# A change to a kernel

A Trainium2 kernel in Tile. Each change is traced through the code before it is run; then its result is given, and at the end why.

## The inputs

From the reference program:

~~~python
D_MODEL = 1024
BATCH = 1
SEQ = 2048
DEPTH = 2
GRID_W = 64
NA_HEADS = 8
NA_HEAD_DIM = 64
NA_WIN_ROWS = 8
NA_WIN_COLS = 16
NA_QBLOCK = 16
NA_KBLOCK = NA_QBLOCK + NA_WIN_COLS
WIDTH_A = NA_HEADS * NA_HEAD_DIM
GLA_HEADS = 4
GLA_DK = 64
GLA_DV = 128
GLA_RANK = 16
GLA_GATE_NORM = 16.0
WIDTH_B = GLA_HEADS * GLA_DV
HGRN_HEADS = 4
HGRN_DIM = 128
WIDTH_C = HGRN_HEADS * HGRN_DIM
SSD_HEADS = 8
SSD_HEAD_DIM = 64
SSD_GROUPS = 2
SSD_STATE = 128
SSD_CONV = 4
SSD_CHUNK = 64
WIDTH_D = SSD_HEADS * SSD_HEAD_DIM
SSD_CONV_CH = WIDTH_D + 2 * SSD_GROUPS * SSD_STATE
CONV_PAD = (SSD_CONV // 2, (SSD_CONV - 1) // 2)
REC_CHUNK = 16
N_EVEN = (DEPTH + 1) // 2
N_ODD = DEPTH // 2
EVEN_SPLITS = (WIDTH_A, WIDTH_A, WIDTH_A, WIDTH_A, GLA_HEADS * GLA_DK, GLA_HEADS * GLA_DK, WIDTH_B, WIDTH_B, GLA_RANK, GLA_RANK)
ODD_SPLITS = (WIDTH_C, WIDTH_C, WIDTH_C, WIDTH_C, WIDTH_C, WIDTH_D, SSD_CONV_CH, SSD_HEADS, SSD_HEADS)
DEEPNORM_ALPHA = (2 * DEPTH) ** 0.25
~~~

The reference program's inputs, by name, type and shape:

~~~text
x: float32 [1, 2048, 1024]
c: float32 [1, 1024]
ada_w: float32 [2, 1024, 3072]
ada_b: float32 [2, 3072]
ln_g: float32 [2, 1024]
ln_b: float32 [2, 1024]
e_w_in: float32 [1, 1024, 3616]
e_rpb: float32 [1, 8, 15, 31]
e_gla_w_up: float32 [1, 2, 16, 256]
e_gla_b: float32 [1, 2, 256]
e_gla_norm_g: float32 [1, 128]
e_w_out: float32 [1, 1024, 1024]
o_w_in: float32 [1, 1024, 4112]
hgrn_lb: float32 [2, 512]
o_hgrn_norm_g: float32 [1, 128]
o_conv_w: float32 [1, 4, 1024]
o_conv_b: float32 [1, 1024]
o_dt_bias: float32 [1, 2, 8]
o_a_log: float32 [1, 2, 8]
o_d_skip: float32 [1, 8]
o_ssm_norm_g: float32 [1, 512]
o_w_out: float32 [1, 1024, 1024]
~~~

## The kernel

This version passes the check below. Parts that the changes do not touch are left out, as marked.

~~~python
import math
from contextlib import ExitStack
import numpy as np
import concourse.bass as bass
import concourse.tile as tile
from concourse import mybir
from concourse._compat import with_exitstack
F32 = mybir.dt.float32
F32R = mybir.dt.float32r
I32 = mybir.dt.int32
AF = mybir.ActivationFunctionType
ALU = mybir.AluOpType
AX = mybir.AxisListType
PSUM = bass.MemoryType.PSUM
DRAM = bass.MemoryType.DRAM
P = 128
S = 2048
D = 1024
ND = D // P
NT = S // P
NG = S // 512
ALPHA = 4.0 ** 0.25
class Env:
    pass
# ... lines 25 to 73 left out
def gate_row(e, pool, tags, bank, gcol):
# ... lines 75 to 79 left out
    gate = pool.tile([P, D], F32, name="gate", tag=gtag, bufs=gbufs)
# ... lines 81 to 86 left out
class InProj:
    def __init__(self, e, x_dram, cols, w_flat, hp, wpools, sp, ps):
        self.e, self.x, self.cols, self.w = e, x_dram, cols, w_flat
        self.hp, self.wpools, self.sp, self.ps = hp, wpools, sp, ps
        self.hH, self.hL = [None, None], [None, None]
        self.turnw = 0
    def turned(self, half, g, d0, bank=None, xt=None):
        e, nc = self.e, self.e.nc
        r0 = half * HALF + g * 512
        if xt is None:
            xt = self.wpools[0].tile([P, 4, 2 * P], F32, name="xt", tag="wraw", bufs=e.raw_bufs)
        nc.sync.dma_start(xt, self.x[r0:r0 + 512, d0 * P:(d0 + 2) * P].rearrange("(t p) c -> p t c", p=P))
        pts = []
        for k in range(2):
            pt = bank("pt") if bank else self.ps.tile([P, 512], F32, name="pt", tag="o", bufs=e.o_bufs)
            for i in range(4):
                nc.tensor.transpose(pt[:, i * P:(i + 1) * P], xt[:, i, k * P:(k + 1) * P], e.ident)
            pts.append(pt)
        return pts
    def modulated(self, g, d, pt, act=False):
        e, nc, cols = self.e, self.e.nc, self.cols
        if d == 0:
            self.hH[g] = self.hp.tile([P, ND, 512], F32R, name="hH", tag=f"hH{g}")
            self.hL[g] = self.hp.tile([P, ND, 512], F32R, name="hL", tag=f"hL{g}")
        hH, hL = self.hH[g], self.hL[g]
        hf = self.sp.tile([P, 512], F32, name="hf", tag="st", bufs=e.st_bufs)
        if act:
            nc.scalar.activation(hf, pt, AF.Identity, bias=cols[:, d:d + 1], scale=cols[:, 8 + d:9 + d])
        else:
            nc.vector.tensor_scalar(hf, pt, cols[:, 8 + d:9 + d], cols[:, d:d + 1], ALU.mult, ALU.add)
        nc.scalar.copy(hH[:, d, :], hf)
        (nc.vector if d % 2 and not act else nc.gpsimd).tensor_sub(hL[:, d, :], hf, hH[:, d, :].bitcast(F32))
    def build(self, half, g, xtile=None, bank=None):
        for d0 in range(0, ND, 2):
            for k, pt in enumerate(self.turned(half, g, d0, bank=bank, xt=xtile and xtile(d0 // 2))):
                self.modulated(g, d0 + k, pt)
            yield
    def load(self, u):
        h, l, parts = self.loading(u)
        run(parts)
        return h, l
    def loading(self, u):
        e, nc, n = self.e, self.e.nc, u["n"]
        wp = self.wpools[self.turnw]
        self.turnw ^= 1
        h = wp.tile([P, ND * n], F32R, name="wh", tag="wh", bufs=1)
        l = wp.tile([P, ND * n], F32R, name="wl", tag="wl", bufs=1)
        def parts():
            src = self.w[u["w0"]:u["w0"] + P * ND * n].rearrange("(p x) -> p x", p=P)
            m = ND * n // 2
            for j in range(2):
                raw = self.wpools[0].tile([P, m], F32, name="wraw", tag="wraw", bufs=e.raw_bufs)
                sl = slice(j * m, (j + 1) * m)
                nc.sync.dma_start(raw, src[:, sl])
                nc.scalar.copy(h[:, sl], raw)
# ... lines 142 to 148 stand in the diff
        sl = slice(i * P, (i + 1) * P)
        for d in range(ND):
            if u["kind"] == "ch":
                ops = ((wh[:, d, sl], hH[:, d, :]), (wh[:, d, sl], hL[:, d, :]), (wl[:, d, sl], hH[:, d, :]))
                oo = o
            else:
                ops = ((hH[:, d, sl], wh[:, d, :]), (hH[:, d, sl], wl[:, d, :]), (hL[:, d, sl], wh[:, d, :]))
# ... lines 156 to 169 stand in the diff
            run(self.blocks(u, w, half, g))
    def start(self, u0, u1, tile, pbank, ada):
        e, nc = self.e, self.e.nc
        w = [[self.wpools[x].tile([P, ND, 256], F32R, name=nm, tag=nm, bufs=1) for nm in ("wh", "wl")] for x in range(2)]
        os = [[pbank("o" + u["name"]) for _ in range(2)] for u in (u0, u1)]
        more = self.build(0, 1, lambda n: tile([P, 4, 2 * P], "xt%d" % n))
        for p in range(ND // 2):
            ds = slice(2 * p, 2 * p + 2)
            pts = self.turned(0, 0, 2 * p, pbank, tile([P, 4, 2 * P], "xt"))
            with e.tc.high_priority(offset=100):
                ada(p)
            raw = tile([P, 2, 2, 256], "w0")
            for x, u in enumerate((u0, u1)):
                src = self.w[u["w0"]:u["w0"] + P * ND * 256].rearrange("(p d n) -> p d n", p=P, d=ND)
                nc.sync.dma_start(raw[:, x], src[:, ds])
                nc.scalar.copy(w[x][0][:, ds], raw[:, x])
                nc.gpsimd.tensor_sub(w[x][1][:, ds], raw[:, x], w[x][0][:, ds].bitcast(F32))
            for k, pt in enumerate(pts):
                self.modulated(0, 2 * p + k, pt, True)
            if p == ND // 2 - 1:
                next(more)
                next(more)
            for d in range(2 * p, 2 * p + 2):
                hH, hL = self.hH[0][:, d, :], self.hL[0][:, d, :]
                for x in range(2):
                    wh, wl = w[x]
                    for i in range(2):
                        sl = slice(i * P, (i + 1) * P)
                        for m, (a, b) in enumerate(((wh[:, d, sl], hH), (wh[:, d, sl], hL), (wl[:, d, sl], hH))):
                            nc.tensor.matmul(os[x][i], a, b, start=d == 0 and m == 0, stop=d == ND - 1 and m == 2)
        run(more)
        for x, u in enumerate((u0, u1)):
            for i in range(2):
                u["evac"](self, i, 0, os[x][i])
        yield
        for x, u in enumerate((u0, u1)):
            run(self.blocks(u, w[x], 0, 1))
        yield
    def turn(self, t0, t1, half, u0, u1, nxt, xtile, bank):
        w0, w1 = self.load(t0), self.load(t1)
        run(self.blocks(t0, w0, half, 0))
        run(self.blocks(t1, w1, half, 0))
        mix(self.build(nxt, 0, xtile, bank), self.blocks(t0, w0, half, 1))
        w0 = self.load(u0)
        run(self.blocks(t1, w1, half, 1))
        w1 = self.load(u1)
        mix(self.build(nxt, 1, xtile, bank), self.blocks(u0, w0, nxt, 0))
        run(self.blocks(u1, w1, nxt, 0))
        run(self.blocks(u0, w0, nxt, 1))
        run(self.blocks(u1, w1, nxt, 1))
# ... lines 220 to 225 stand in the diff
        for g in list(gs):
            if next(g, gs) is gs:
                gs.remove(g)
def ch_evac(e, dsts, funcs, scales, order=None):
    nc = e.nc
    def evac(ip, b, t0, o):
        st = ip.sp.tile([P, 512], F32, name="st", tag="st", bufs=e.st_bufs)
        so = st
        if order == "q":
            so = st.rearrange("p (n r c) -> p r n c", n=4, c=16)
            o = o.rearrange("p (r n c) -> p r n c", n=4, c=16)
        elif order == "k":
            so = st.rearrange("p (b c r) -> p b r c", b=2, r=4)
# ... lines 239 to 244 left out
        else:
            nc.scalar.activation(so, o, funcs[b], scale=scales[b])
        nc.sync.dma_start(dsts[b][:, t0:t0 + 512], st)
    return evac
def tok_evac(e, dst, n, func=AF.Copy, extra=None, tiles=False):
    nc, pair = e.nc, []
    def evac(ip, t0, o):
        k = t0 // P % 2
        if k == 0:
            pair[:] = [ip.sp.tile([P, 2, 256], F32, name="st", tag="st", bufs=e.st_bufs)]
        st = pair[0][:, k]
        if func == AF.Copy and k:
            nc.vector.tensor_copy(st, o[:, :256])
        elif func == AF.Silu and e.silu_by_sigmoid:
            nc.scalar.activation(st, o[:, :256], AF.Sigmoid)
            nc.vector.tensor_tensor(st, st, o[:, :256], ALU.mult)
        else:
            nc.scalar.activation(st, o[:, :256], func)
        if tiles:
            t1 = t0 - k * P
            nc.sync.dma_start(dst[t1:t1 + 2 * P, :].rearrange("(c r) n -> r c n", r=4)[2 * k:2 * k + 2], st)
        elif k:
            nc.sync.dma_start(dst[t0 - P:t0 + P, :].rearrange("(k p) c -> p k c", p=P), pair[0])
        if extra is not None:
            extra(ip, t0, o[:, 256:n])
    return evac
CH = 128
SC = 4
SW = SC * CH
NSEG = S // SW
def view(t, off, dims, p0=0, p1=P):
    a = t[p0:p1]
    return bass.AP(tensor=a.tensor, offset=a.offset + off, ap=[list(a.ap[0])] + [list(d) for d in dims])
class Rec:
    def __init__(self, e, pool, ps, heads, gcol, diag_scale, cd, name):
        self.e, self.pool, self.ps, self.heads, self.gcol = e, pool, ps, heads, gcol
        self.diag_scale, self.name, self.cd, self.od = diag_scale, name, cd, 1 - cd
        dr = e.dram
        self.opart = [[dr.tile([P, SW], F32, name=f"op{name}_{h}_{s}") for s in range(NSEG)] for h in range(len(heads))]
        self.qu = [dr.tile([P, 2, SW], F32, name=f"qu{name}_{s}") for s in range(NSEG)]
        self.deco = e.const.tile([P, NSEG * SC], F32, name=f"decb{name}")
        self.ca = None
        self.cb = None
    def bank(self, name):
        return self.ps.tile([P, 512], F32, name=name, tag="rg", bufs=self.e.rg_bufs)
    def blocks(self, lhs, rhs):
        nc = self.e.nc
        self.e.turn ^= 1
        pts = [self.ps.tile([P, SC, 32], F32, name="fine", tag=f"rf{hi}{self.e.turn}", bufs=1)
               for hi in range(len(self.heads))]
        for c in range(SC):
            for hi, (p0, k, *_r) in enumerate(self.heads):
                for b in range(4):
                    col = c * CH + b * 32
                    nc.tensor.matmul(pts[hi][b * 32:(b + 1) * 32, c, :], lhs(p0, k, col, b), rhs(p0, k, col, b),
                                     start=True, stop=True, tile_position=(p0, b * 32))
        return pts
    def pass_a(self, sg, prepared, v_load, par):
        e, nc, pool, heads = self.e, self.e.nc, self.pool, self.heads
# ... lines 304 to 306 left out
        T = pool.tile([P, 2 * SW], F32, name="T", tag=f"T{par}", bufs=1)
        S32 = pool.tile([P, nh, SC, 32], F32, name="S32", tag=f"S32{par}", bufs=1)
        Sf = pool.tile([P, nh, SC, CH], F32, name="Sf", tag=f"Sf{par}", bufs=1)
        pt = self.blocks(lambda p0, k, col, b: q[p0:p0 + k, col:col + 32],
                         lambda p0, k, col, b: kd[p0:p0 + k, col:col + 32])
        for hi in range(nh):
            nc.scalar.activation(S32[:, hi], pt[hi], AF.Copy, scale=self.diag_scale)
        tcur, toff, nb, tnext = F, 0, SW, 0
        for lev in range(7):
# ... lines 316 to 344 left out
            else:
                pts = [self.bank("l64")[:, :SC * 64].rearrange("p (c i) -> p c i", c=SC) for _ in heads]
# ... lines 347 to 368 left out
            tcur, toff, nb = T, tnext, n2
# ... lines 370 to 373 left out
        KT = pool.tile([P, 2, SC, CH], F32, name="KT", tag="KT", bufs=e.kt_bufs)
# ... lines 375 to 396 left out
        before = self.scan(pool, "stw", e.stw_bufs, "ca", cd, lambda c: T[:, toff + (1 - cd) * SC + c:][:, :1],
                           lambda c: pus[cd][:, c, :])
# ... lines 399 to 408 left out
        for hi, po in enumerate(pos):
            oo = pool.tile([P, SW], F32, name="oo", tag="uo", bufs=e.oo_bufs)
            nc.scalar.copy(oo, po.rearrange("p c v -> p (c v)"))
            nc.sync.dma_start(self.opart[hi][sg], oo)
    def scan(self, pool, tag, bufs, ctag, d, dec, u):
# ... lines 414 to 416 left out
        order = list(range(SC)) if d == 0 else list(range(SC - 1, -1, -1))
        st = [getattr(self, ctag)] + [stw[:, x, :] for x in range(SC - 1)] + [nxt]
        before = {}
# ... lines 420 to 437 left out
        before = rc.scan((tags[x]["stwb"][2:] or [pool])[0], *tags[x]["stwb"][:2], "cb", rc.od, lambda c: rc.deco[:, sg * SC + c:sg * SC + c + 1],
                         lambda c: qu[:, 1, c, :])
        mine = []
        for hi, (p0, k, gate, y) in enumerate(rc.heads):
# ... lines 442 to 465 left out
        py = bank("pyb")
# ... lines 467 to 470 left out
def hgrn_prep(e, pool, q_d, z_d, lb, ub):
    nc = e.nc
    def prep(sg):
        cs = slice(sg * SW, (sg + 1) * SW)
        q = pool.tile([P, SW], F32, name="q", tag="q", bufs=1)
        nc.sync.dma_start(q, q_d[:, cs])
        F = pool.tile([P, 2 * SW], F32, name="F", tag="F", bufs=2)
# ... lines 478 to 483 left out
        nc.scalar.activation(Kp, Kp, AF.Sigmoid, scale=-1.0)
# ... lines 485 to 491 left out
def gla_prep(e, pool, bank, q_d, k_d, lr_d, wup, bcol):
    nc = e.nc
    def prep(sg):
        cs = slice(sg * SW, (sg + 1) * SW)
        q = pool.tile([P, SW], F32, name="q", tag="q", bufs=2)
        nc.sync.dma_start(q, q_d[:, cs])
        F = pool.tile([P, 2 * SW], F32, name="F", tag="F", bufs=2)
# ... lines 499 to 510 left out
        for d in range(2):
            nc.tensor.matmul(pzs[d], wup[32 * d:32 * d + 16], lr[32 * d:32 * d + 16], start=True, stop=True,
                             tile_position=(32 * d, 0))
        for d in range(2):
            o = (1 - d) * SW
            pz = pzs[d]
            nc.vector.tensor_scalar(m[:, o:o + SW], pz, bcol[:, d:d + 1], 0.0, ALU.add, ALU.min)
            nc.scalar.activation(F[:, o:o + SW], pz, AF.Abs, bias=bcol[:, d:d + 1])
        nc.scalar.activation(F, F, AF.Exp, scale=-1.0)
        nc.scalar.activation(F, F, AF.Ln, bias=1.0)
        nc.gpsimd.tensor_tensor(m, m, F, ALU.subtract)
        nc.scalar.activation(F, m, AF.Exp, scale=1.0 / 16.0)
        nc.vector.tensor_tensor(Q.rearrange("p (a b) -> p a b", a=2), F.rearrange("p (a b) -> p a b", a=2),
                                q.unsqueeze(1).broadcast_to([P, 2, SW]), ALU.mult)
        return q, F, Q, Kp, kd
    return prep
def v_loader(e, pool, v_d, n):
    nc = e.nc
    def v_load(sg):
        v = pool.tile([P, SC, n], F32, name="v", tag="v", bufs=e.v_bufs)
        nc.sync.dma_start(v, v_d[sg * SW:(sg + 1) * SW, :].rearrange("(c p) n -> p c n", p=P))
        return v
    return v_load
NA_R0 = (0, 4, 12, 20)
NA_NR = (12, 16, 16, 12)
NA_RT = (0, 1, 1, 2)
NA_C0 = (0, 8, 24, 40)
NA_W = (24, 32, 32, 24)
NA_CT = (0, 1, 1, 2)
NA_TOFF = {}
_o = 0
for _rt, _nr in ((0, 12), (1, 16), (2, 12)):
    for _ct, _w in ((0, 24), (1, 32), (2, 24)):
        NA_TOFF[_rt, _ct] = _o
        _o += _nr * _w
NA_TAB = _o
def na_index():
    idx = np.full((P, NA_TAB), -1, np.int64)
    for rg in (0, 1, 3):
        for n in (0, 1, 3):
            off = NA_TOFF[NA_RT[rg], NA_CT[n]]
            for qi in range(P):
                r, c = 8 * rg + qi // 16, 16 * n + qi % 16
                rs = min(max(r - 4, 0), 24)
                cs = min(max(c - 8, 0), 48)
                for kr in range(rs, rs + 8):
                    for kc in range(cs, cs + 16):
# ... lines 558 to 640 stand in the diff
        for c in range(ND):
            raw = pool.tile([P, D], F32, name="woraw", tag=tag, bufs=2)
            nc.sync.dma_start(raw, w_dram[c * P:(c + 1) * P, :])
            nc.vector.tensor_tensor(raw, raw, gate, ALU.mult)
            nc.scalar.copy(wH[c], raw)
            nc.gpsimd.tensor_sub(wL[c], raw, wH[c].bitcast(F32))
    return w
def gated_ahead(e, pool, tag, w_dram, gate, name):
    nc = e.nc
    wd = e.dram.tile([P, ND, D], F32, name=f"wo{name}")
    for c in range(ND):
        raw = pool.tile([P, D], F32, name="woraw", tag=tag, bufs=2)
        nc.sync.dma_start(raw, w_dram[c * P:(c + 1) * P, :])
        nc.vector.tensor_tensor(raw, raw, gate, ALU.mult)
        nc.sync.dma_start(wd[:, c], raw)
    def w(wH, wL):
        for c in range(ND):
            raw = wL[c].bitcast(F32)
            nc.sync.dma_start(raw, wd[:, c])
            nc.scalar.copy(wH[c], raw)
            (nc.vector if c % 2 else nc.gpsimd).tensor_sub(wL[c], raw, wH[c].bitcast(F32))
    return w
class OutProj:
    def __init__(self, e, pool, wtile, lntile, bank, w, lng_d, lnb_d, y_d, x_d, out_d):
        nc = e.nc
        self.e, self.pool, self.bank = e, pool, bank
        self.y, self.x, self.out = y_d, x_d, out_d
        ws = [[wtile(x, h) for x in range(2)] for h in range(2)]
        self.wH, self.wL = ([ws[c // 4][x][:, c % 4] for c in range(ND)] for x in range(2))
        self.lntile = lntile
        w(self.wH, self.wL)
        self.ln, self.ln_d = None, (lng_d, lnb_d)
    def tiles(self, ts, late=None):
# ... lines 674 to 690 stand in the diff
                src = yr[:, c:d]
# ... lines 692 to 697 stand in the diff
            self.ln = []
            for n, d in zip(("lng", "lnb"), self.ln_d):
                self.ln.append(self.lntile(n))
# ... lines 701 to 715 stand in the diff
        nc.gpsimd.tensor_scalar(rs[:, 0:1], mv[:, 1:2], 1e-5, None, ALU.add)
        nc.gpsimd.tensor_tensor(rs[:, 0:1], rs[:, 0:1], e.mhalf[:, 0:1], ALU.pow)
        for n in range(2):
            ns = slice(n * 512, (n + 1) * 512)
            nc.vector.scalar_tensor_tensor(r[:, ns], r[:, ns], mv[:, 0:1], lng[:, ns], ALU.subtract, ALU.mult)
            nc.scalar.activation(r[:, ns], r[:, ns], AF.Copy, scale=rs[:, 0:1])
            (nc.vector if last else nc.gpsimd).tensor_tensor(r[:, ns], r[:, ns], lnb[:, ns], ALU.add)
            if last:
# ... lines 724 to 729 stand in the diff
        self.e, self.dz, self.y, self.gcol = e, dz, y_d, gcol
        self.cur = {}
        dr = e.dram
        self.xc = dr.tile([P, 4, S], F32, name="xc")
        self.tok = dr.tile([S, 768], F32, name="xtok")
        self.sbd = [dr.tile([P, 512], F32, name=f"sbd{c}") for c in range(NC)]
    def prepare(self, pool, dtb_d, alog_d, dskip_d):
        nc = self.e.nc
        self.row = pool.tile([P, 16], F32, name="dtrow")
        nc.sync.dma_start(self.row, dtb_d.broadcast_to([P, 16]))
        self.nea = pool.tile([P, 16], F32, name="nea")
        nc.sync.dma_start(self.nea, alog_d.broadcast_to([P, 16]))
        nc.scalar.activation(self.nea, self.nea, AF.Exp)
        nc.vector.tensor_scalar(self.nea, self.nea, -1.0, None, ALU.mult)
        self.dskip = pool.tile([P, 8], F32, name="dskip")
        nc.sync.dma_start(self.dskip, dskip_d.broadcast_to([P, 8]))
# ... lines 746 to 749 left out
        self.ed = {nm: t(f"ed{nm}", 8) for nm in ("kf", "qf", "kb", "qb")}
    def steps(self, pool, tp, bank, dt_raw, half):
        e, nc = self.e, self.e.nc
        n = NC // 2
        hs = slice(half * n, (half + 1) * n)
        dt = self.dt[:, hs]
        bc = lambda r: r.unsqueeze(1).broadcast_to([P, n, 16])
        z = tp[:, 0]
        nc.vector.tensor_tensor(z, dt_raw[:, hs], bc(self.row), ALU.add)
        ab = tp[:, 1]
        nc.scalar.activation(ab, z, AF.Abs)
        nc.scalar.activation(ab, ab, AF.Exp, scale=-1.0)
        s = tp[:, 2]
        nc.vector.tensor_scalar(s, ab, 2.0, None, ALU.add)
        nc.vector.reciprocal(s, s)
        nc.vector.tensor_tensor(s, s, ab, ALU.mult)
        s2 = tp[:, 3]
        nc.vector.tensor_tensor(s2, s, s, ALU.mult)
        h = ab
        nc.vector.tensor_scalar(h, s2, 2.0 / 17.0, None, ALU.mult)
        for m in (15, 13, 11, 9, 7, 5, 3):
            nc.vector.scalar_tensor_tensor(h, h, 2.0 / m, s2, ALU.add, ALU.mult)
        nc.vector.scalar_tensor_tensor(h, h, 2.0, s, ALU.add, ALU.mult)
        nc.vector.scalar_tensor_tensor(dt, z, 0.0, h, ALU.max, ALU.add)
        a = z
        nc.vector.tensor_tensor(a, dt, bc(self.nea), ALU.mult)
        nc.scalar.copy(self.aHr[:, hs], a)
        nc.vector.tensor_tensor(self.aL[:, hs], a, self.aH[:, hs], ALU.subtract)
        for nm, m, d in (("kf", "gt", 0), ("qf", "le", 0), ("kb", "lt", 1), ("qb", "ge", 1)):
            pt = bank("sp")
            nc.tensor.matmul(pt[:, :n * 8], e.tri[m], a[:, :, d * 8:(d + 1) * 8], start=True, stop=True)
            t = self.ed[nm][:, hs]
            nc.scalar.activation(t, pt[:, :n * 8].rearrange("p (c h) -> p c h", h=8), AF.Exp)
            if nm[0] == "k":
                nc.vector.tensor_tensor(t, t, dt[:, :, d * 8:(d + 1) * 8], ALU.mult)
        pt = bank("sp")
        nc.tensor.matmul(pt[:, :n * 16], e.ones, a.rearrange("p c h -> p (c h)"), start=True, stop=True)
        nc.scalar.activation(self.tot[:, hs].rearrange("p c h -> p (c h)"), pt[:, :n * 16], AF.Exp)
# ... lines 788 to 827 left out
    def update(self, c, d, x, b, pool, bank, xw=None):
# ... lines 829 to 845 left out
    def local(self, c, pool, bank):
        e, nc = self.e, self.e.nc
        cs = slice(c * P, (c + 1) * P)
# ... lines 849 to 883 left out
    def forward(self, c, pool, bank):
        e, nc = self.e, self.e.nc
        cs = slice(c * P, (c + 1) * P)
# ... lines 887 to 892 left out
        py = bank("py")
# ... lines 894 to 899 left out
        for d, st in ((0, self.sf), (1, sb)):
# ... lines 901 to 915 left out
        nc.scalar.activation(t, acc, AF.Square, accum_out=ss)
        nc.gpsimd.tensor_scalar(ss, ss, 1.0 / 512, 1e-6, ALU.mult, ALU.add)
        nc.gpsimd.tensor_tensor(ss, ss, e.mhalf[:, 0:1], ALU.pow)
        nc.scalar.activation(acc, acc, AF.Copy, scale=ss)
        pt = bank("pt")
        for i in range(4):
            nc.tensor.transpose(pt[:, i * P:(i + 1) * P], acc[:, i * P:(i + 1) * P], e.ident)
        yo = pool.tile([P, 4, P], F32, name="syo", tag="kd", bufs=1)
# ... lines 924 to 946 left out
def unit_table(us):
    t, off = {}, 0
    for nm, kind, cols in us:
# ... lines 950 to 954 left out
    for _, _, cols in us:
# ... lines 956 to 959 left out
def trunk(ctx, tc, i, out):
# ... lines 961 to 964 left out
    cp = e.const = ctx.enter_context(tc.tile_pool(name="const", bufs=1, reuse_waits="tile"))
    dr = e.dram = ctx.enter_context(tc.tile_pool(name="dram", bufs=1, space=DRAM))
# ... lines 967 to 970 left out
    e.ident = const("ident", [P, P])
# ... lines 972 to 987 left out
    def banks(pool, tag, bufs):
        return lambda name: pool.tile([P, 512], F32, name=name, tag=tag, bufs=bufs)
    e.silu_by_sigmoid = False
    U = unit_table(e_units())
    chd = lambda n: dr.tile([P, S], F32, name=n)
    aq, ak, ag = ([chd(f"a{x}{h}") for h in range(4)] for x in "qkg")
    bq, bk = ([chd(f"b{x}{h}") for h in range(2)] for x in "qk")
    bg = [chd(f"bg{h}") for h in range(4)]
    av, bv = ([dr.tile([S, 256], F32, name=f"{x}v{h}") for h in range(2)] for x in "ab")
# ... lines 997 to 1001 left out
    ip = InProj(e, i["x"], None, i["e_w"], opened("hp0", "left"), [opened("wa0", "left"), opened("wb0", "left")],
# ... lines 1003 to 1006 left out
    ip.cols = cp.tile([P, 2 * ND], F32, name="modc0")
    def first(shape, name):
        tag, bufs = ("acc", 2) if name == "acc" else ("adw", 1 if name == "xt3" else 16)
# ... lines 1010 to 1013 left out
    st = ip.start(U["bqk0"], U["bqk1"], first,
                  lambda n: tps.tile([P, 512], F32, name=n, tag="pt" if n == "pt" else "oa", bufs=2 if n == "pt" else 4),
# ... lines 1016 to 1023 left out
    mp = opened("gla", "right")
    mps = opened("glaps", "right", space=PSUM)
# ... lines 1026 to 1037 left out
    for t in range(2):
        U[f"bv{t}"]["evac"] = tok_evac(e, bv[t], 272, extra=lr_extra(t))
        U[f"av{t}"]["evac"] = tok_evac(e, av[t], 256, tiles=True)
        U[f"bg{t}"]["evac"] = ch_evac(e, bg[2 * t:2 * t + 2], [AF.Silu] * 2, [1.0] * 2)
        U[f"ag{t}"]["evac"] = ch_evac(e, ag[2 * t:2 * t + 2], [AF.Silu] * 2, [1.0] * 2)
        U[f"aq{t}"]["evac"] = ch_evac(e, aq[2 * t:2 * t + 2], [C] * 2, [0.125] * 2, "q")
        U[f"ak{t}"]["evac"] = ch_evac(e, ak[2 * t:2 * t + 2], [C] * 2, [1.0] * 2, "k")
    recs = [Rec(e, mp, mps, [(64 * j, 64, bg[2 * t + j], y[512 + (2 * t + j) * P:512 + (2 * t + j + 1) * P])
                             for j in range(2)], gg, 2.0, 0, f"g{t}") for t in range(2)]
    preps = [gla_prep(e, mp, recs[t].bank, bq[t], bk[t], lr, gw[:, t * P:(t + 1) * P], gb[:, t, :])
             for t in range(2)]
    vls = [v_loader(e, mp, bv[t], 256) for t in range(2)]
    btags = [{"qul": (f"T{t}", 1), "stwb": (f"qm{t}", 1), "sq": (f"S32{t}", 1),
              "opl": (("F", "Kp")[t], 2), "gt": (("Q", "kd")[t], 2)} for t in range(2)]
    def units(names, half):
        for nm in names.split():
            ip.unit(U[nm], half)
    next(st)
    obank = banks(ip.ps, "o", 2)
    ad0 = ada_cols(e, adp, 1, obank, csil, i["ada_w"][0], i["ada_bc"][0], (2,), "g")
    ad1 = ada_cols(e, adp, 1, obank, csil, i["ada_w"][1], i["ada_bc"][1], (0, 1, 2), "1")
    gcol0, cols1 = next(ad0), next(ad1)
    for half in range(2):
        units("bv0 bv1", half)
        segs = [(sg, t) for sg in (2 * half, 2 * half + 1) for t in range(2)]
        ready = [preps[t](sg) for sg, t in segs[:2]]
        for x, (sg, t) in enumerate(segs):
            with tc.high_priority(offset=2000):
                recs[t].pass_a(sg, ready[x], vls[t], t)
                if x + 2 < len(segs):
                    ready.append(preps[segs[x + 2][1]](segs[x + 2][0]))
        if half == 0:
            next(ad0)
            for nms in ("bg0 bg1", "ag0 ag1", "aq0 ak0"):
                units(nms, 0)
                if next(ad0, None) is None:
                    next(ad1)
                next(ad1)
            units("aq1 ak1", 0)
            ip.turn(U["av0"], U["av1"], 0, U["bqk0"], U["bqk1"], 1,
                    lambda n: adp.tile([P, 4, 2 * P], F32, name="xt", tag="adw", bufs=1), banks(mps, "rg", 2))
    run(ad1)
    units("bg0 bg1 aq0", 1)
    for sg, nms in ((3, "ak0"), (2, "av0"), (1, "aq1"), (0, "")):
        with tc.high_priority(offset=2000):
            pass_b(e, recs, sg, mp, banks(mps, "rg", 2), btags)
        units(nms, 1)
# ... lines 1085 to 1112 stand in the diff
    e.o_bufs, e.st_bufs = 2, 3
    U = unit_table(o_units())
    bank = banks(opened("pt1", "right", space=PSUM), "pt", 4)
    mix(ip.build(1, 0, bank=bank), op.tiles((3, 2), (3, 4)))
    mix(ip.build(1, 1, bank=bank), op.tiles((1, 0), (3, 4)))
    w0 = ip.load(U["qf0"])
    closed("pt1", "po0", "pw0", "pops0")
    e.silu_by_sigmoid = True
    cq, cg = ([chd(f"c{x}{h}") for h in range(4)] for x in "qg")
    cz = [dr.tile([P, 2, S], F32, name=f"cz{h}") for h in range(4)]
    xbc = [chd(f"xbc{j}") for j in range(8)]
    ci = [dr.tile([S, 256], F32, name=f"ci{h}") for h in range(2)]
# ... lines 1125 to 1130 left out
    for m in ("gt", "lt"):
        e.trir[m] = cp.tile([P, P], F32R, name=f"r_{m}")
        nc.scalar.copy(e.trir[m], e.tri[m])
# ... lines 1134 to 1140 left out
    mx = lp.tile([P, 4], F32, name="mx")
    nc.vector.tensor_tensor(mx, hl[:, 0], hl[:, 1], ALU.max)
    nc.vector.tensor_tensor(hl, hl, mx.unsqueeze(1).broadcast_to([P, 2, 4]), ALU.subtract)
    nc.scalar.activation(hl, hl, AF.Exp)
    nc.vector.tensor_tensor(mx, hl[:, 0], hl[:, 1], ALU.add)
    nc.vector.reciprocal(mx, mx)
    nc.vector.tensor_tensor(hl, hl, mx.unsqueeze(1).broadcast_to([P, 2, 4]), ALU.mult)
    nc.vector.tensor_tensor(lb, hl[:, 0], hl[:, 1], ALU.add)
    nc.vector.tensor_tensor(lb, lb, hl[:, 0], ALU.subtract)
    nc.vector.tensor_scalar(ub, lb, -1.0, 1.0, ALU.mult, ALU.add)
# ... lines 1151 to 1155 left out
    ip.wpools[1] = opened("wb1", "left")
    kp = opened("conv", "left")
    mp = opened("hgrn", "left")
    mps = opened("hgrnps", "left", space=PSUM)
# ... lines 1160 to 1184 left out
    def back(sg):
# ... lines 1186 to 1188 left out
    def steps(half):
        with tc.high_priority(offset=2000):
            sd.steps(sp, mp.tile([P, 4, NC // 2, 16], F32, name="dtt", tag="KT", bufs=1), xbank, dt_raw, half)
# ... lines 1192 to 1194 left out
    def bbank(name):
        return mps.tile([P, 512], F32, name=name, tag="rg" if name == "pob" else "sd", bufs=2)
# ... lines 1197 to 1203 left out
    gate = gate_row(e, mp, (("T0", 1), ("T1", 1)), lambda n: mps.tile([P, 512], F32, name=n, tag="rf00", bufs=1), cols1[:, 2 * ND:])
    wout1 = gated_ahead(e, mp, "Q", i["o_w_out"], gate, "1")
    units("ci0", 1)
    hgrn(0, 1)
    units("qf1", 1)
    hgrn(1, 1)
    units("ci1 qf2 b1", 1)
    hgrn(2, 1)
    units("qf3", 1)
    hgrn(3, 1)
    units("x0 x1 x2 x3", 1)
    sd.prepare(sp, i["dt_bias"], i["a_log"], i["d_skip"])
    steps(1)
    conv(3)
    back(3)
    units("g0 g1", 1)
    ip.turn(U["dz0"], U["dz1"], 1, U["qf0"], U["b0"], 0, lambda n: mp.tile([P, 4, 2 * P], F32, name="xt", tag=f"T{n % 2}", bufs=1), banks(mps, "rg", 2))
    units("ci0", 0)
    hgrn(0, 0)
    units("qf1", 0)
    hgrn(1, 0)
    units("g0 ci1", 0)
    steps(0)
    units("x0 x1 x2 x3", 0)
# ... lines 1228 to 1230 left out
    back(2)
    conv(1)
    units("qf2", 0)
    back(1)
    units("b1", 0)
    conv(0)
    units("qf3", 0)
    hgrn(2, 0)
    hgrn(3, 0)
    back(0)
    units("g1", 0)
    late = []
    late.append((U["dz0"], ip.load(U["dz0"])))
    run(ip.blocks(*late[-1], 0, 0))
    late.append((U["dz1"], ip.load(U["dz1"])))
    run(ip.blocks(*late[-1], 0, 0))
    other(2, 0)
    for u, w in late:
        run(ip.blocks(u, w, 0, 1))
# ... lines 1250 to 1255 stand in the diff
        tag, bufs = pbank[name]
        return mps.tile([P, 512], F32, name=name, tag=tag, bufs=bufs)
    ftags = [{"qul": ("F", 2), "stwb": ("stw", 1), "sq": ("S320", 1), "og": ("KT", 1)},
             {"qul": ("F", 2), "stwb": ("stwb", 1, wp), "sq": ("S321", 1), "opl": ("uo", 1), "gt": ("q", 1)}]
    sd.local(0, mp, sbank)
    sd.local(1, mp, sbank)
    op = OutProj(e, wp, lambda x, h: ip.hp.tile([P, ND // 2, D], F32R, name=f"wo{x}{h}", tag=f"h{'HL'[x]}{h}"),
                 lambda n: mp.tile([P, D], F32, name=n, tag="Kp", bufs=2), obank,
                 wout1, i["ln_g"][1], i["ln_b"][1], y, x1, out)
    for c in range(NC):
        if 0 < c < NC - 1:
            sd.local(c + 1, mp, sbank)
        if c % 4 == 1 and c < 12:
            other(2, c // 4 + 1, ftags)
        op.tile(c, (4, 8), c == NC - 1, sd.forward(c, mp, sbank))
    closed("po1", "pops1", "hp1", "hgrn", "hgrnps", "conv", "wb1", "hgrnc", "ssdc")
def layout(inp):
# ... lines 1273 to 1286 left out
    r["na_tab"] = np.ascontiguousarray(flat[:, na_index()])
# ... lines 1288 to 1300 left out
    r["ident"] = np.eye(P, dtype=np.float32)
# ... lines 1302 to 1326 left out
~~~

## The check

Each version is built for the chip and then run in the instruction-level simulator with its race detector on. The run must end, and the outputs must be finite and agree with the reference within bounds. A version can fail by a data race, a semaphore race, a deadlock, NaN or inf, wrong values, a read of memory that it has not written, or a refusal by the build. The simulator fills memory that was never written with NaN and refuses most reads of bytes that still belong to an earlier tile. Tile gives a tile its slot at its first write; tiles of one tag take their slots in the order in which the code first writes them, while other ready work may be reordered; a deadlock over slots is found when the kernel is built. The race detector takes semaphore waits and drains, with what follows from them, as order. Queue order serves between TensorE's matmuls and transposes, except in the row-tile case below; on another engine it does not order a compute instruction's write after an earlier compute instruction's read, whatever the distance. It also counts as data races, when nothing orders them, two engines on one PSUM bank and 32-partition quadrant, reads included; two matmuls from different row tiles of one tiling mode into one bank and quadrant; and two Pool instructions in which different Q7 cores both read or both write the same 16 partitions, the cores being counted from each operand's start partition. A wait on an engine's compute instruction covers its earlier compute instructions. Most reads of SBUF or PSUM bytes last written under another tensor's name are refused, padding included.

## Change 1, to the kernel above

~~~diff
--- before.py
+++ after.py
@@ -142,7 +142,7 @@
                 (nc.vector if e.wl_dve else nc.gpsimd).tensor_sub(l[:, sl], raw, h[:, sl].bitcast(F32))
                 yield
         return *(t.rearrange("p (d n) -> p d n", d=ND) for t in (h, l)), parts()
-    def block(self, u, wh, wl, half, g, i):
+    def block(self, u, wh, wl, half, g, i, fine=False):
         e, nc, n = self.e, self.e.nc, u["n"]
         hH, hL = self.hH[g], self.hL[g]
         o = self.ps.tile([P, 512], F32, name="o" + u["name"], tag="o", bufs=e.o_bufs)
@@ -156,14 +156,22 @@
                 oo = o[:, :n]
             for m, (a, b) in enumerate(ops):
                 nc.tensor.matmul(oo, a, b, start=d == 0 and m == 0, stop=d == ND - 1 and m == 2)
+            if fine and d % 2 and d < ND - 1:
+                yield
         if u["kind"] == "ch":
             u["evac"](self, i, half * HALF + g * 512, oo)
         else:
             u["evac"](self, half * HALF + g * 512 + i * P, oo)
-    def blocks(self, u, w, half, g):
+    def blocks(self, u, w, half, g, fine=False):
         for i in range(u["n"] // P if u["kind"] == "ch" else 4):
-            self.block(u, *w, half, g, i)
+            yield from self.block(u, *w, half, g, i, fine)
             yield
+    def fine(self, u, half):
+        def steps():
+            w = self.load(u)
+            for g in range(2):
+                yield from self.blocks(u, w, half, g, True)
+        return steps(), 8 * (u["n"] // P if u["kind"] == "ch" else 4)
     def unit(self, u, half):
         w = self.load(u)
         for g in range(2):
@@ -220,6 +228,17 @@
 def run(g):
     for _ in g:
         pass
+def weave(back, n, *fronts):
+    fronts = [s for f in fronts for s in [f]]
+    steps = sum(k for _, k in fronts)
+    gen = (x for f, _ in fronts for x in f)
+    done = 0
+    for j in range(n):
+        next(back, None)
+        while done * n < (j + 1) * steps:
+            done += 1
+            next(gen, None)
+    run(gen)
 def mix(*gs):
     gs = list(gs)
     while gs:
@@ -558,83 +577,121 @@
                         p = ((kr - NA_R0[rg]) // 4 * NA_W[n] + kc - NA_C0[n]) * 4 + kr % 4
                         idx[qi, off + p] = (kr - r + 7) * 31 + (kc - c + 15)
     return idx
-def na_block(e, pool, ps, bank, rg, hp, q_d, k_d, v_d, vcol, gate_d, tab_d, y_d):
-    nc = e.nc
-    nr = NA_NR[rg]
-    nb = nr // 4
-    ts_ = slice(rg * 512, (rg + 1) * 512)
-    k0 = NA_R0[rg] * 64
-    rt = NA_RT[rg]
-    q = pool.tile([P, 512], F32, name="naq", tag="naq", bufs=1)
-    nc.sync.dma_start(q, q_d[:, ts_])
-    k = pool.tile([P, 1024], F32, name="nak", tag="nak", bufs=1)
-    nc.sync.dma_start(k[:, :nr * 64], k_d[:, k0:k0 + nr * 64])
-    gate = pool.tile([P, 512], F32, name="nag", tag="nag", bufs=2)
-    nc.sync.dma_start(gate, gate_d[:, ts_])
-    o0, o1 = NA_TOFF[rt, 0], NA_TOFF[rt, 2] + nr * 24
-    tabs = []
-    for h in range(2):
-        t = pool.tile([P, 1280], F32, name="nat", tag="nat", bufs=2)
-        nc.sync.dma_start(t[:, :o1 - o0], tab_d[2 * hp + h, :, o0:o1])
-        tabs.append(t)
-    vs = pool.tile([P, 4, 4, P], F32, name="nav", tag="nav", bufs=2)
-    vt = v_d[k0:k0 + nr * 64, vcol:vcol + P].rearrange("(b x) d -> x b d", x=256)
-    for n in range(4):
-        nc.sync.dma_start(vs[:4 * NA_W[n], n, :nb, :], vt[4 * NA_C0[n]:4 * (NA_C0[n] + NA_W[n])])
-    qH = pool.tile([P, 512], F32R, name="qH", tag="qH", bufs=2)
-    qL = pool.tile([P, 512], F32R, name="qL", tag="qL", bufs=2)
-    kH = pool.tile([P, 1024], F32R, name="kH", tag="kH", bufs=2)
-    kL = pool.tile([P, 1024], F32R, name="kL", tag="kL", bufs=2)
-    nc.scalar.copy(qH, q)
-    nc.vector.tensor_sub(qL, q, qH.bitcast(F32))
-    nc.scalar.copy(kH[:, :nr * 64], k[:, :nr * 64])
-    nc.vector.tensor_sub(kL[:, :nr * 64], k[:, :nr * 64], kH[:, :nr * 64].bitcast(F32))
-    kHv, kLv = (t.rearrange("p (b x) -> p b x", x=256) for t in (kH, kL))
-    yp = ps.tile([P, 4, P], F32, name="nay", tag="nay", bufs=e.nay_bufs)
-    for h in range(2):
-        p0 = 64 * h
-        sl = slice(p0, p0 + 64)
-        mx = pool.tile([P, 4], F32, name="namx", tag="namx", bufs=3)
-        sm = pool.tile([P, 4], F32, name="nasm", tag="nasm", bufs=3)
-        pr = []
+class Na:
+    LAG = (0, 2, 3)
+    def __init__(self, e, pool, ps, bank, tab_d, src):
+        self.e, self.pool, self.ps, self.bank, self.tab, self.src = e, pool, ps, bank, tab_d, src
+    def block(self, rg, hp):
+        e, nc, pool = self.e, self.e.nc, self.pool
+        b = Env()
+        b.rg, b.hp = rg, hp
+        b.q, b.k, v_d, vcol, b.gate_d, b.y = self.src(hp)
+        b.nr, b.nb, b.rt = NA_NR[rg], NA_NR[rg] // 4, NA_RT[rg]
+        k0 = NA_R0[rg] * 64
+        b.ts, b.ks = slice(rg * 512, (rg + 1) * 512), slice(k0, k0 + b.nr * 64)
+        b.vs = vs = pool.tile([P, 4, 4, P], F32, name="nav", tag="nav", bufs=2)
+        vt = v_d[b.ks, vcol:vcol + P].rearrange("(b x) d -> x b d", x=256)
+        b.kb = []
         for n in range(4):
-            w = NA_W[n]
-            nk = nr * w
-            off = NA_TOFF[rt, NA_CT[n]] - o0
-            sc = bank("nas")
-            qs = slice(n * P, (n + 1) * P)
-            ks = (slice(0, nb), slice(4 * NA_C0[n], 4 * (NA_C0[n] + w)))
-            for m, (a, b) in enumerate(((qH, kHv), (qH, kLv), (qL, kHv))):
-                nc.tensor.matmul(sc[:, :nk], a[sl, qs], b[sl, ks[0], ks[1]], start=m == 0, stop=m == 2,
-                                 tile_position=(p0, 0))
-            p = pool.tile([P, 512], F32, name="nap", tag="nap", bufs=e.nap_bufs)
-            nc.vector.tensor_tensor_reduce(p[:, :nk], sc[:, :nk], tabs[h][:, off:off + nk], -1.0, 3.0e38,
-                                           ALU.add, ALU.min, mx[:, n:n + 1])
-            nc.scalar.activation(p[:, :nk], p[:, :nk], AF.Exp, bias=mx[:, n:n + 1], scale=-1.0,
-                                 accum_out=sm[:, n:n + 1])
-            pr.append(p)
+            w4 = 4 * NA_W[n]
+            kb = w4 if b.nb * w4 % P else P
+            b.kb.append(kb)
+            for j in range(b.nb * w4 // kb):
+                at = j * kb
+                while at < (j + 1) * kb:
+                    r, x = divmod(at, w4)
+                    m = min(w4 - x, (j + 1) * kb - at)
+                    nc.sync.dma_start(vs[at - j * kb:at - j * kb + m, n, j, :],
+                                      vt[4 * NA_C0[n] + x:4 * NA_C0[n] + x + m, r])
+                    at += m
+        return b
+    def head(self, b, h):
+        e, nc, pool = self.e, self.e.nc, self.pool
+        s = Env()
+        hs, nk = slice(64 * h, 64 * h + 64), b.nr * 64
+        q = pool.tile([P, 512], F32, name="naq", tag="naq", bufs=1)
+        k = pool.tile([P, 1024], F32, name="nak", tag="nak", bufs=1)
+        for o in range(2):
+            os_ = slice(64 * o, 64 * o + 64)
+            nc.sync.dma_start(q[os_], b.q[hs, b.ts])
+            nc.sync.dma_start(k[os_, :nk], b.k[hs, b.ks])
+        s.o0, o1 = NA_TOFF[b.rt, 0], NA_TOFF[b.rt, 2] + b.nr * 24
+        s.tab = pool.tile([P, 1280], F32, name="nat", tag="nat", bufs=2)
+        nc.sync.dma_start(s.tab[:, :o1 - s.o0], self.tab[2 * b.hp + h, :, s.o0:o1])
+        s.q = pool.tile([P, 512], F32R, name="qS", tag="qS", bufs=2)
+        kH = pool.tile([P, 1024], F32R, name="kH", tag="kH", bufs=2)
+        kL = pool.tile([P, 1024], F32R, name="kL", tag="kL", bufs=2)
+        nc.scalar.copy(s.q, q)
+        nc.vector.tensor_sub(s.q[64:], q[64:], s.q[64:].bitcast(F32))
+        nc.scalar.copy(kH[:, :nk], k[:, :nk])
+        nc.vector.tensor_sub(kL[:, :nk], k[:, :nk], kH[:, :nk].bitcast(F32))
+        s.k = [t.rearrange("p (b x) -> p b x", x=256) for t in (kH, kL)]
+        s.mx = pool.tile([P, 4], F32, name="namx", tag="namx", bufs=3)
+        s.sm = pool.tile([P, 4], F32, name="nasm", tag="nasm", bufs=3)
+        s.p, s.pts = [None] * 4, [None] * 4
+        return s
+    def scores(self, b, h, s, n):
+        nc, w = self.e.nc, NA_W[n]
+        nk = b.nr * w
+        off = NA_TOFF[b.rt, NA_CT[n]] - s.o0
+        sc = self.bank("nas")
+        for m, k in enumerate(s.k):
+            nc.tensor.matmul(sc[:, :nk], s.q[:, n * P:(n + 1) * P], k[:, :b.nb, 4 * NA_C0[n]:4 * (NA_C0[n] + w)],
+                             start=m == 0, stop=m == 1)
+        p = s.p[n] = self.pool.tile([P, 512], F32, name="nap", tag="nap", bufs=self.e.nap_bufs)
+        mx, sm = s.mx[:, n:n + 1], s.sm[:, n:n + 1]
+        nc.vector.tensor_tensor_reduce(p[:, :nk], sc[:, :nk], s.tab[:, off:off + nk], -1.0, 3.0e38, ALU.add, ALU.min, mx)
+        nc.scalar.activation(p[:, :nk], p[:, :nk], AF.Exp, bias=mx, scale=-1.0, accum_out=sm)
         nc.vector.reciprocal(sm, sm)
-        for n in range(4):
-            w = NA_W[n]
-            nk = nr * w
-            p = pr[n]
-            nc.gpsimd.tensor_tensor(p[:, :nk], p[:, :nk], sm[:, n:n + 1].broadcast_to([P, nk]), ALU.mult)
-            pt = ps.tile([P, 4, P], F32, name="napt", tag="napt", bufs=e.napt_bufs)
-            for b in range(nb):
-                nc.tensor.transpose(pt[:4 * w, b, :], p[:, b * 4 * w:(b + 1) * 4 * w], e.ident)
-            pts = pool.tile([P, 4, P], F32, name="napts", tag="napts", bufs=3)
-            if n % 2:
-                nc.vector.tensor_copy(pts[:4 * w, :nb], pt[:4 * w, :nb])
-            else:
-                nc.scalar.copy(pts[:4 * w, :nb], pt[:4 * w, :nb])
-            for b in range(nb):
-                nc.tensor.matmul(yp[sl, n, :], vs[:4 * w, n, b, p0:p0 + 64], pts[:4 * w, b, :],
-                                 start=b == 0, stop=b == nb - 1, tile_position=(0, p0))
-    yo = pool.tile([P, 512], F32, name="nayo", tag="nayo", bufs=2)
-    gv = gate.rearrange("p (r n c) -> p n r c", n=4, c=16)
-    nc.vector.tensor_tensor(yo.rearrange("p (r n c) -> p n r c", n=4, c=16),
-                            yp.rearrange("p n (r c) -> p n r c", c=16), gv, ALU.mult)
-    nc.sync.dma_start(y_d[:, ts_], yo)
+        nc.gpsimd.tensor_tensor(p[:, :nk], p[:, :nk], sm.broadcast_to([P, nk]), ALU.mult)
+    def turned(self, b, h, s, n):
+        e, nc, kb = self.e, self.e.nc, b.kb[n]
+        nj = b.nr * NA_W[n] // kb
+        pt = self.ps.tile([P, 4, P], F32, name="napt", tag="napt", bufs=e.napt_bufs)
+        for j in range(nj):
+            nc.tensor.transpose(pt[:kb, j, :], s.p[n][:, j * kb:(j + 1) * kb], e.ident)
+        pts = s.pts[n] = self.pool.tile([P, 4, P], F32, name="napts", tag="napts", bufs=3)
+        if n % 2:
+            nc.vector.tensor_copy(pts[:kb, :nj], pt[:kb, :nj])
+        else:
+            nc.scalar.copy(pts[:kb, :nj], pt[:kb, :nj])
+    def values(self, b, h, s, n):
+        e, nc, kb = self.e, self.e.nc, b.kb[n]
+        nj = b.nr * NA_W[n] // kb
+        if n == 0:
+            s.yp = self.ps.tile([P, 4, P], F32, name="nay", tag="nay", bufs=e.nay_bufs)
+            if h == 0:
+                b.gate = self.pool.tile([P, 512], F32, name="nag", tag="nag", bufs=2)
+                nc.sync.dma_start(b.gate, b.gate_d[:, b.ts])
+                b.yo = self.pool.tile([P, 512], F32, name="nayo", tag="nayo", bufs=2)
+        for j in range(nj):
+            nc.tensor.matmul(s.yp[:, n, :], b.vs[:kb, n, j, :], s.pts[n][:kb, j, :], start=j == 0, stop=j == nj - 1)
+        if n == 3:
+            sl = slice(64 * h, 64 * h + 64)
+            nc.vector.tensor_tensor(b.yo[sl].rearrange("p (r n c) -> p n r c", n=4, c=16),
+                                    s.yp[sl].rearrange("p n (r c) -> p n r c", c=16),
+                                    b.gate[sl].rearrange("p (r n c) -> p n r c", n=4, c=16), ALU.mult)
+            if h:
+                nc.sync.dma_start(b.y[:, b.ts], b.yo)
+    def steps(self, blocks):
+        heads = [(x, h) for x in range(len(blocks)) for h in range(2)]
+        bs, hs = {}, {}
+        def fetch(y):
+            if y < len(heads):
+                x, h = heads[y]
+                if h == 0:
+                    bs[x] = self.block(*blocks[x])
+                hs[y] = self.head(bs[x], h)
+        stages = tuple(zip(self.LAG, (self.scores, self.turned, self.values)))
+        fetch(0)
+        for j in range(4 * len(heads) + self.LAG[-1]):
+            if j % 4 == 1:
+                fetch(j // 4 + 1)
+            for lag, stage in stages:
+                y, n = divmod(j - lag, 4)
+                if 0 <= y < len(heads):
+                    stage(bs[heads[y][0]], heads[y][1], hs[y], n)
+                yield
 def gated(e, pool, tag, w_dram, gate):
     nc = e.nc
     def w(wH, wL):
@@ -674,17 +731,19 @@
         for t in ts:
             self.tile(t, late)
             yield
-    def tile(self, t, late=None, last=False, ready=None):
+    def tile(self, *a, **k):
+        run(self.steps(*a, **k))
+    def steps(self, t, late=None, last=False, ready=None, across=False):
         e, nc, pool = self.e, self.e.nc, self.pool
         sl = slice(t * P, (t + 1) * P)
         c0, c1 = late or (ND, ND)
         yr = pool.tile([P, c0 if ready is not None else ND, P], F32, name="yr", tag="yr", bufs=2)
-        yH = pool.tile([P, ND, P], F32R, name="yH", tag="yH", bufs=1)
+        yH = pool.tile([P, ND, P], F32R, name="yH", tag="yH", bufs=e.y_bufs)
         yL = pool.tile([P, ND, P], F32R, name="yL", tag="yL", bufs=1)
         order = [*range(c0), *range(c1, ND), *range(c0, c1)]
-        for c, d in ((0, c0), (c1, ND), (c0, c1)):
+        def fetch(c, d):
             if c == d:
-                continue
+                return
             if c == c0 and ready is not None:
                 src = ready
             else:
@@ -692,6 +751,10 @@
                 nc.sync.dma_start(src, self.y[c * P:d * P, sl].rearrange("(c p) t -> p c t", p=P))
             nc.scalar.copy(yH[:, c:d], src)
             nc.vector.tensor_sub(yL[:, c:d], src, yH[:, c:d].bitcast(F32))
+        fetch(0, c0)
+        fetch(c1, ND)
+        if not across:
+            fetch(c0, c1)
         r = pool.tile([P, D], F32, name="r", tag="xr", bufs=3)
         nc.sync.dma_start(r, self.x[sl, :])
         if self.ln is None:
@@ -701,15 +764,24 @@
                 nc.sync.dma_start(self.ln[-1], d.broadcast_to([P, D]))
         lng, lnb = self.ln
         st = pool.tile([P, 2, 6], F32, name="bst", tag="bst", bufs=2)
-        for n in range(2):
+        os, k = {}, 0
+        ops = ((yH, self.wH), (yH, self.wL), (yL, self.wH))
+        cut = ND - (c1 - c0)
+        prods = [(c, m) for cs in (order[:cut], order[cut:]) for ms in ((0, 1), (2,)) for c in cs for m in ms]
+        for x, n in [(x, n) for x in range(24) for n in range(2)] if across else [(x, n) for n in range(2) for x in range(24)]:
             ns = slice(n * 512, (n + 1) * 512)
-            o = self.bank("oo")
-            for c in order:
-                for m, (a, b) in enumerate(((yH, self.wH), (yH, self.wL), (yL, self.wH))):
-                    nc.tensor.matmul(o, a[:, c, :], b[c][:, ns], start=c == order[0] and m == 0,
-                                     stop=c == order[-1] and m == 2)
-            nc.vector.scalar_tensor_tensor(r[:, ns], r[:, ns], ALPHA, o, ALU.mult, ALU.add)
-            nc.vector.bn_stats(st[:, n], r[:, ns])
+            c, m = prods[x]
+            if x == 0:
+                os[n] = self.bank("oo")
+            nc.tensor.matmul(os[n], ops[m][0][:, c, :], ops[m][1][c][:, ns], start=x == 0, stop=x == 23)
+            k += 1
+            if across and k == 24:
+                fetch(c0, c1)
+            if k % 2 == 0 and k < 48:
+                yield
+            if x == 23:
+                nc.vector.scalar_tensor_tensor(r[:, ns], r[:, ns], ALPHA, os[n], ALU.mult, ALU.add)
+                nc.vector.bn_stats(st[:, n], r[:, ns])
         mv = pool.tile([P, 2], F32, name="mv", tag="mv", bufs=2)
         nc.vector.bn_aggr(mv, st)
         rs = pool.tile([P, 2], F32, name="rs", tag="rs", bufs=2)
@@ -724,6 +796,7 @@
                 nc.sync.dma_start(self.out[sl, ns], r[:, ns])
         if not last:
             nc.sync.dma_start(self.out[sl, :], r)
+        yield
 NC = S // P
 class Ssd:
     def __init__(self, e, gcol, dz, y_d):
@@ -1085,28 +1158,26 @@
     closed("gla", "glaps", "adp")
     mp = opened("na", "right")
     mps = opened("naps", "right", space=PSUM)
-    e.nap_bufs, e.napt_bufs, e.nay_bufs = 6, 2, 1
-    def na(rg, hp):
-        na_block(e, mp, mps, banks(mps, "nas", 3), rg, hp, aq[hp], ak[hp], av[hp // 2], (hp % 2) * P, ag[hp], i["na_tab"],
-                 y[hp * P:(hp + 1) * P])
-    units("ak1 ag0", 1)
-    na(3, 0)
-    units("av1", 1)
-    na(3, 1)
-    units("ag1", 1)
+    e.nap_bufs, e.napt_bufs, e.nay_bufs, e.y_bufs = 6, 2, 2, 2
+    na = Na(e, mp, mps, banks(mps, "nas", 2), i["na_tab"],
+            lambda hp: (aq[hp], ak[hp], av[hp // 2], (hp % 2) * P, ag[hp], y[hp * P:(hp + 1) * P]))
+    na = na.steps([(rg, hp) for rg in (3, 2, 1, 0) for hp in range(4)])
+    units("ag0", 1)
+    weave(na, 36, ip.fine(U["ak1"], 1), ip.fine(U["av1"], 1))
+    weave(na, 24, ip.fine(U["ag1"], 1))
     closed("pp0", "sp0", "wb0", "wa0", "hp0", "glac")
     wwp = opened("pw0", "left")
     wp = opened("po0", "left")
     obank = banks(opened("pops0", "left", space=PSUM), "oo", 2)
-    na(3, 2)
-    na(3, 3)
     gate = gate_row(e, wp, (("xr", 3), ("xr", 3)), obank, gcol0)
     op = OutProj(e, wp, lambda x, h: wwp.tile([P, ND // 2, D], F32R, name=f"wo{x}{h}"),
                  lambda n: wp.tile([P, D], F32, name=n), obank, gated(e, wp, "yr", i["e_w_out"], gate), i["ln_g"][0], i["ln_b"][0], y, i["x"], x1)
-    for rg in (2, 1, 0):
-        for hp in range(4):
-            na(rg, hp)
-            op.tile(4 * (rg + 1) + 3 - hp)
+    for _ in range(36):
+        next(na)
+    for t in range(15, 4, -1):
+        weave(na, 24 if t > 7 else 32, (op.steps(t, *(((3, 4), False, None, True) if t % 4 == 3 else ())), 24))
+    run(na)
+    op.tile(4)
     closed("na", "naps")
     ip = InProj(e, x1, cols1, i["o_w"], opened("hp1", "right"), [opened("wa1", "right"), None], opened("sp1", "right"),
                 opened("pp1", "right", space=PSUM))
@@ -1250,6 +1321,7 @@
     closed("pp1", "sp1", "wa1")
     wp = opened("po1", "right")
     obank = banks(opened("pops1", "right", space=PSUM), "oo", 2)
+    e.y_bufs = 1
     sd.kp = kp
     pbank = {"pcb": ("rf00", 1), "pt": ("rf00", 1), "pd": ("rf01", 1), "py": ("rg", 2), "pin": ("sd", 2), "pu": ("sd", 2)}
     def sbank(name):
~~~

### Trace

1. The hunks in order.
- `block` and `blocks` gain `fine`; `block` becomes a generator. `fine` returns a generator and a count. Same `o` banks, `st`, `wh`/`wl`.
- `weave` interleaves one generator with others.
- `na_block` becomes class `Na`: stacked q and k (`qS`, `kH`, `kL`), repacked `nav`, `nay` now full height, per-column `nasm`; tag `qL` is gone.
- `OutProj.tile` becomes `steps`: `yH` takes `e.y_bufs`, products are reordered, and `across` keeps two `oo` banks open with a late fetch.
- Driver: `nas` 3 to 2, `nay` 1 to 2, `y_bufs` 2, a new order; later `y_bufs` 1.

2. Does any call of the generator `block` now do nothing? The printed caller is `yield from self.block(...)` in `blocks`. With `fine` false it yields nothing and runs through, evacuation included. Left-out lines may hold other callers; none is printed.

3. Count of `fine`: in one block, `d % 2 and d < ND - 1` gives d = 1, 3, 5, then `blocks` yields once: 4. A `ch` unit of n = 256 has 2 blocks per g, 16 in all, equal to 8 * 2. A token unit has 4 per g, 32 in all, equal to 8 * 4. `weave` ends with `run(gen)`, so nothing is dropped.

4. Numbering of `na`: 16 blocks, 32 heads, j from 0 to 130, three yields each, 393. Next number m runs stage (m-1)%3 of j = (m-1)//3. Consumption is 36 + 24 + 36 + 8*24 + 3*32 = 384; `run(na)` takes the last 9. No bare `next(na)` exhausts it.

5. Are the projections emitted before `na` reads them? Blocks 0 and 1 (hp 0, 1) use aq0, ak0, av0 and ag0, all emitted before the first weave. Block 2 (hp 2) is head 4, fetched at j = 13, in next 40. The first weave stops at 36 and drains ak1 and av1, so `ak[2]` and `av[1]` are written in program order first.
The gate: `b.gate_d` is read in `values` for head 4, n = 0, j = 19, which is next 60, the last of the second weave. There `next(back)` precedes the front. After the 23rd trip `done` is the least integer with done*24 >= 23*16 = 368, so 16. All 16 steps of ag1 have run, and the 16th includes the last evacuation. The read follows the write.

6. Does `OutProj` read `y` before `na` writes it? At tile 15, 96 nexts are done. Chunks 0..2 of rg 3: head 5 ends at j = 26, next 81. Chunk 3: head 7 ends at j = 34, next 105, the ninth of the weave. The late fetch is at k == 24, in the twelfth front step, one step per trip, so after next 108. Tile 11: 192 done, chunk 3 at 201, fetch after 204. Tile 7, with 32 trips: 288 done, chunk 3 at 297; the twelfth front step comes at trip 15, next 303. Tile 4 follows `run(na)`. Tiles 14, 13 and 12 start after the whole of rg 3. All these pairs are in program order, and Tile adds the waits.

7. Products: with late (3,4), `cut` = 7, giving 14 + 7 entries without chunk 3, then 3 with it, 24. Interleaved over two n, chunk 3 is first used at k = 43, after the fetch at 24. With no late, cut = 8 and 16 + 8 = 24. With (4,8), 12 + 12. Start at x 0 and stop at x 23 hold per bank; the two open groups lie in separate banks, so neither clears the other's written-bits. The Trainium skill (PSUM) confines that clearing to one bank. Steps yielded: 23 + 1 = 24, the number passed.

8. Repacked keys. nr = 12, w = 24: w4 = 96, 288 % 128 = 32, kb = 96, nj = 3. nr = 12, w = 32: kb = 128, nj = 3. nr = 16, w = 24: 384 % 128 = 0, kb = 128, nj = 3; j = 0 takes 96 rows of r = 0 and 32 of r = 1; j = 1 takes 64 of r = 1 and 64 of r = 2; j = 2 takes 32 of r = 2 and 96 of r = 3. nr = 16, w = 32: 4 of 128. Columns of `p` run as block * w4 + x, the order of `na_index`, so the transposed rows meet the same keys. Every row up to kb is written before `b.vs[:kb, n, j, :]` reads it.

9. Stacked scores: `s.q` has rounded q in rows 0-63; rows 64-127 are overwritten by q minus its rounding. `kH` and `kL` repeat the head in both halves. The two matmuls sum qH·kH + qL·kH + qH·kL + qL·kL, which is the full product. `tensor_sub` on `[64:]` starts all operands in one quadrant, and its output aligns exactly with its input. Only `:nk` of k is written and only nb*256 = nk is read.

10. `nay`: all 128 v columns give 128 output rows, and head h uses rows 64h on. Four groups share the bank, each finished before the next start; the clear touches bits, not data. `yo` halves are written for h = 0 and h = 1, then stored. The multiply takes one PSUM and one SBUF input, which VectorE allows.

11. Could slots deadlock? `nap`: three live of 6. `napts`: allocated at lag 2, used at lag 3, two of 3. `nav`: block x+1 is first written at j = 8x+5, block x-1 last read at 8x+2; two slots suffice. `qS`, `kH`, `kL`, `nat`: head y+1 is fetched while y runs and y-1 is scored. `nag`/`nayo` at 2 and `nay` at 2 fit. Front tiles are whole before the next begins, so the two `oo` banks and the single `yL` recycle.

12. Per-column `sm`: accumulate, reciprocal, then the Pool multiply on all partitions from 0; every Pool operand starts alike, so core ownership agrees. ScalarE and VectorE cross by Tile's waits.

13. Space. PSUM: 2 + 2 + 2 plus `oo` 2 = 8 banks. SBUF beside `na`: `qL` frees 4 KiB and `yH` adds 4 KiB, no growth. Later, `po0` keeps two `yH` beside `hp1`, `wa1` and `sp1`: pw0 64 KiB, po0 about 40, hp1 64, wa1 about 16 plus `raw_bufs` * 4, sp1 6. That is 190 plus raw slots and const, against about 208. `raw_bufs` and part of const are left out, so the total cannot be formed; 4 KiB of growth there stays the one open refusal.

14. Weighing: every order and count traced comes out consistent, among them the ag1 gate read at next 60, closed by `while done * n < (j + 1) * steps` with 16 steps done by then. The unformed SBUF total is the main doubt. The version is expected to pass.

Verdict before the run: it passes the check (chance of passing: 77 in 100).

### Result

The version passed the check.

## Why change 1 passed

A near version produced NaN or inf:

~~~text
NonfiniteError: y_66 has 16384 nan elements, 100%
~~~

From that version to this one:

~~~diff
--- before.py
+++ after.py
@@ -742,7 +742,7 @@
         yL = pool.tile([P, ND, P], F32R, name="yL", tag="yL", bufs=1)
         order = [*range(c0), *range(c1, ND), *range(c0, c1)]
-        for c, d in ((0, c0), (c1, ND), (c0, c1)):
+        def fetch(c, d):
             if c == d:
-                continue
+                return
             if c == c0 and ready is not None:
                 src = ready
@@ -752,4 +752,8 @@
             nc.scalar.copy(yH[:, c:d], src)
             nc.vector.tensor_sub(yL[:, c:d], src, yH[:, c:d].bitcast(F32))
+        fetch(0, c0)
+        fetch(c1, ND)
+        if not across:
+            fetch(c0, c1)
         r = pool.tile([P, D], F32, name="r", tag="xr", bufs=3)
         nc.sync.dma_start(r, self.x[sl, :])
@@ -772,4 +776,6 @@
             nc.tensor.matmul(os[n], ops[m][0][:, c, :], ops[m][1][c][:, ns], start=x == 0, stop=x == 23)
             k += 1
+            if across and k == 24:
+                fetch(c0, c1)
             if k % 2 == 0 and k < 48:
                 yield
~~~

The place that could most easily break is the read of `y` chunk 3 at tile 15. In program order, 36 + 24 + 36 = 96 steps of `na` precede its weave. Chunk 3 of row group 3 is stored when head 7 finishes: j = 34, the 105th step, which is trip 9 of the weave. Tile only adds waits for the order in which the code writes accesses, so a read emitted earlier gets whatever the DRAM holds.

In this version `if not across:` skips the early fetch and `if across and k == 24:` makes it in the twelfth front step, after `na` step 108. Tiles 11 and 7 keep the same order: store at 201 and 297, fetch after 204 and 303. The first product that needs chunk 3 is at k = 43, so the fetch is also early enough.

The near version fetched all ranges in one loop at the first front step, after `na` step 97, eight steps before the store. Its message fits: 16384 elements are 128 × 128, exactly `self.y[c * P:d * P, sl]` for one chunk, and 100% NaN is the simulator's never-written fill. That `y_66` is this `y`, and tile 15 the reader, is likely; the message names neither. The rule comes from the code's emission order and the stated NaN fill.

On a chip. No chip run of this version is shown, and a pass in the simulator leaves that open.

The trace in hindsight. Step 6 decided it: 81, 105, 108, 201, 204, 297 and 303 all recount, and it covers the fetch that the near version got wrong. Step 14 names the ag1 gate; all 16 steps of ag1 are done on trip 23, and 15 on trip 22.

One false step: step 11, "y-1 is scored". At j = 4y + 1 the head in `scores` is y; head y-1 is in `turned` (n = 3) and `values` (n = 2). Two slots still suffice.

Step 13 left the SBUF total open because `raw_bufs` and part of the constants are not printed; the pass settles that the build accepts it. Step 5 takes ag1 as a "ch" unit from its `ch_evac`; the unit list is left out.

To carry over. When a consumer is woven into a generator that produces its DRAM input, count the emission step of the producer's last store against the step of the consumer's fetch, for each tile that overlaps its own row group.
